# A change to a kernel

A Trainium2 kernel in raw Bass. Each change is traced through the code before it is run; then its result is given, and at the end why.

## The inputs

From the reference program:

~~~python
D_MODEL = 1024
BATCH = 1
SEQ = 256
DEPTH = 2
HGRN_HEADS = 8
HGRN_EXPAND = 128
HGRN_VDIM = 128
HGRN_KEY_WIDTH = HGRN_HEADS * HGRN_EXPAND
HGRN_VAL_WIDTH = HGRN_HEADS * HGRN_VDIM
HGRN_SCALE = HGRN_EXPAND ** -0.5
CHUNK = 64
F_MIN = 1e-6
CONV_CH = D_MODEL
CONV_K = 3
D_FF = 2816
N_EXPERTS = 8
TOP_K = 2
EPS = 1e-6
N_DENSE = (DEPTH + 1) // 2
N_MOE = DEPTH // 2
IN_SPLITS = (HGRN_KEY_WIDTH, HGRN_KEY_WIDTH, HGRN_VAL_WIDTH, HGRN_VAL_WIDTH,
             CONV_CH, CONV_CH, CONV_CH, D_MODEL, D_MODEL)
IN_WIDTH = sum(IN_SPLITS)
HEAD_DIM = 64
ROT_DIM = HEAD_DIM // 4
ROPE_THETA = 500000.0
Q_BLOCK = 128
NEG = -1e30
PLE_DIM = 256
DA_HEADS = 4
DA_QK = DA_HEADS * 2 * HEAD_DIM
DA_VDIM = 2 * HEAD_DIM
DA_WIDTH = DA_HEADS * DA_VDIM
DSA_HEADS = 8
DSA_WIDTH = DSA_HEADS * HEAD_DIM
IDX_HEADS = 8
IDX_DIM = 64
DSA_TOPK_MAX = 256
NSA_GROUPS = 2
NSA_HPG = 4
NSA_HEADS = NSA_GROUPS * NSA_HPG
NSA_WIDTH = NSA_HEADS * HEAD_DIM
KV_C = NSA_GROUPS * HEAD_DIM
CMP_LEN = 32
def setup_inputs(seed=0):
    out = dict(first_inputs(seed))
    for name, value in second_inputs(seed + 1).items():
        if name != "x":
            out[name + "_2"] = value
    return out
def setup_inputs(seed=0):
    import zlib
    import numpy as np
    out = dict(_drawn_inputs(seed))
    spreads = {}
    factors = {'lower_bounds': 4.711,
     'norm_g_2': 3.622,
     'diff_lambda_2': 3.309,
     'diff_subln_g_2': 8.0,
     'cmp_pe_k_2': 8.0,
     'cmp_pe_v_2': 4.64,
     'ple_norm_g_2': 70.36,
     'final_norm_g_2': 22.705}
    for name, (base, spread) in spreads.items():
        noise = np.random.default_rng([zlib.crc32(name.encode()), seed]).standard_normal(out[name].shape)
        drawn = base * np.exp(spread * noise) if base else spread * noise
        out[name] = __import__('jax').numpy.asarray(drawn.astype(out[name].dtype))
    for name, factor in factors.items():
        out[name] = (out[name] * factor).astype(out[name].dtype)
    return out
~~~

## The kernel

This version passes the check below. Parts that the changes do not touch are left out, as marked.

~~~python
import math
from contextlib import ExitStack
import numpy as np
import concourse.bass as bass
from concourse import mybir
F32 = mybir.dt.float32
I32 = mybir.dt.int32
ALU = mybir.AluOpType
ACT = mybir.ActivationFunctionType
AX_X = mybir.AxisListType.X
P = 128
T = 256
TH = T // P
D = 1024
KD = D // P
W = 512
# ... lines 17 to 23 left out
EPS = 1e-6
# ... lines 25 to 27 left out
CH = 64
# ... lines 29 to 40 left out
BROAD = 4
# ... lines 42 to 49 left out
NCMP = 15
Z_COLS = 5600
A_Q, A_V, A_G = 0, 1024, 1536
B_Q, B_K, B_V, B_G = 2048, 2560, 2624, 2688
I_Q, I_K, I_W = 3200, 3712, 3776
C_Q, C_KC, C_VC, C_KS, C_VS, C_KW, C_VW = 3784, 4296, 4424, 4552, 4680, 4808, 4936
C_G, C_BG = 5064, 5576
T_AQ, T_AK, T_BQ, T_IQ, T_CQ, T_CR, T_IK, T_KS, T_KW, T_BK = 0, 4, 8, 12, 16, 20, 24, 25, 27, 29
Z_ORDER = (6, 7, 8, 9, 0, 1, 4, 5, 3, 10, 2)
UNITS = (("A", 0, (0, 1)), ("A", 0, (2, 3)), ("A", 1, (0, 1)), ("A", 1, (2, 3)),
# ... lines 60 to 62 left out
N_UNITS = len(UNITS)
INDEX = ((0, (0, 1, 2, 3)), (1, (0, 1)), (1, (2, 3)))
# ... lines 65 to 70 stand in the diff
HALF_COUNT = [0]
for _kind, _qh, _cs in UNITS:
# ... lines 73 to 128 left out
EXPERT_PAGE, EXPERT_PAGES, WHOLE = expert_pages()
# ... lines 130 to 139 left out
UP = order_of_ups()
SPLIT_UP = {key: n for n, key in enumerate(key for key in UP if key[0] != "s")}
# ... lines 142 to 145 left out
class Pages:
    def __init__(self):
        self.slot, self.land, self.free, self.top, self.top_free, self.part, self.split = [], [], [], [], [], [], []
        self.first = {}
# ... lines 150 to 153 left out
    def phase(self, name, count, split=True, slots=NP, tops=tuple(range(TOPS)), whole=(), turn=0):
        n0 = len(self.slot)
        self.first[name] = n0
        places = [(n0 + k) % NP for k in range(NP)] + list(range(NP, slots))
        top_places = sorted(tops, key=lambda u: self.top_emptied[u])
        for k in range(count):
            p, u = places[k % slots], top_places[turn % len(tops)]
            parted = split and k not in whole
# ... lines 162 to 171 left out
    PG = Pages()
# ... lines 173 to 189 left out
def build(nc, A, out):
    ctx = ExitStack()
    with ctx:
# ... lines 193 to 238 left out
        zt = area(0, TH, Z_COLS)
# ... lines 240 to 245 left out
        o_tmp, o_acc = area(26048, W), area(26560, W)
        blocks = area(26048, 2, 16, 2 * NCMP)
        vbd = zt[:, 0, C_Q:C_Q + 256].rearrange("p (c d) -> p c d", d=64)
# ... lines 249 to 255 left out
        sTm, _, bias_r = sb_parts("scoresT", [P, 16, CH], [("gap_scores", [P, 512]), ("bias_r", [P, 3, P])])
# ... lines 257 to 267 left out
        ident_r = ctx.enter_context(nc.sbuf_tensor("ident", [P, P], mybir.dt.float32r))[:]
        caus_r = ctx.enter_context(nc.sbuf_tensor("caus", [P, P], mybir.dt.float32r))[:]
        ident, caus = ident_r.bitcast(F32), caus_r.bitcast(F32)
# ... lines 271 to 289 left out
        nlam = sb("nlam", [P, 2])
# ... lines 291 to 302 left out
        st = sb("st", [P, 16])
        nst = sb("nst", [P, 24])
        eps = nst[:, 23:24]
# ... lines 306 to 318 left out
        kcT = sb("kcT", [P, 2, 16])
        pc = sb("pc", [P, 8, 32])
        pcT = sb("pcT", [P, 2, P])
        lg = sb("lg", [P, 10, 8])
        gate = sb("gate", [P, TH, 8])
        psG = ctx.enter_context(nc.psum_tensor("psG", [P, 2, 2, 512], F32))
        psX = ctx.enter_context(nc.psum_tensor("psX", [P, 4, 512], F32))
        PG = pages_of_program()
        landed = [sem(f"landed{p}") for p in range(SLOTS)]
        S = {n: sem(n) for n in NAMES.split()}
# ... lines 329 to 337 left out
        psXc = psX[:].rearrange("p b (c t) -> p (b c) t", t=T)
        psXs = psX[:, 0:2, :].rearrange("p b (s t) -> p (b s) t", t=CH)
        psG4 = psG[:, 0, :, :].rearrange("p b (c t) -> p (b c) t", t=T)
        hTp = (hT_top, hT_rest)
# ... lines 342 to 347 left out
        pT_ps, av_ps, gate_ps = psG[:, 0], psG[:, 1, 0, :], psG[:, 1, 1, :]
        cmp_h, cmp_hT = av_ps[:, 0:P], av_ps[:, P:P + 64]
        cmp_k = av_ps[:, 192:224].rearrange("p (g m) -> p g m", m=16)
        cmp_v = av_ps[:, 256:384].rearrange("p (g d) -> p g d", d=64)
# ... lines 352 to 354 left out
        def raw(p):
            return ring[:, p, :] if p < NP else AR[:, PAGE * (p - NP):PAGE * (p - NP) + PAGE]
        def rest_of(p):
            return ring_rest[:, p, :] if p < NP else rest_more[:, p - NP, :]
        def top_of(u):
            return tops[:, u, :] if u < TOPS else tops_more[:, u - TOPS, :]
# ... lines 361 to 367 stand in the diff
            return psG[:, 1, n % 2 if job == JOBS - 1 else 1 if job < BROAD - 1 else 0, :]
        def part_of_h(n, q=3):
# ... lines 370 to 385 left out
        b_rests = (b_rest[:, 0:4, :], b_rest[:, 4:8, :], bc_rest)
# ... lines 387 to 402 left out
        def _(sp):
            count = [0]
            def small(dst, src):
                sp.dma_start(dst, src).then_inc(params, 16)
                count[0] += 1
            def load(n, src, cols, pitch=None):
                p = PG.slot[n]
                if PG.free[n]:
                    sp.wait_ge(used, PG.free[n])
                dst = raw(p).rearrange("p (a b) -> p a b", b=pitch or cols)
                sp.dma_start(dst[:, 0:src.shape[1], 0:cols], src).then_inc(landed[p], 16)
# ... lines 414 to 446 left out
            def experts():
                sp.wait_ge(S["which_on"], 1)
# ... lines 449 to 459 left out
                for p in range(DENSE):
# ... lines 461 to 467 left out
                    if i is not None:
                        n, c = divmod(i, CHUNKS)
                        if c == 0:
                            s = POSITION[BROAD + n]
                            if s is None:
                                sp.wait_ge(S["extra_on"], 1)
# ... lines 474 to 484 left out
            def small_loads():
                for n, name in enumerate(("norm_ffn", "norm_g_2", "ple_norm_g_2", "lower_bounds")):
                    sp.dma_start(vector_rows[16 * n + 16:16 * n + 32, :],
                                 A[name].rearrange("l (k p) -> (l k) p", p=P)).then_inc(S["vectors_in"], 16)
                sp.dma_start(vector_rows[80:128, :], A["conv_w"].rearrange("l j (k p) -> (l j k) p", p=P)).then_inc(S["vectors_in"], 16)
# ... lines 490 to 516 left out
            def second_layer(l):
                w = A["w_in_2"][l]
                n = PG.first["in2", l]
                for i, t in enumerate(Z_ORDER):
# ... lines 521 to 527 stand in the diff
                        for g in range(2):
                            sp.dma_start(w2k[:, 64 * g:64 * g + 64], A["cmp_w2_k_2"][l]).then_inc(S["cmp_in"], 16)
                        for m, name in enumerate(("cmp_pe_k_2", "cmp_pe_v_2")):
                            sp.dma_start(pcT[16 * m:16 * m + 16, 0, :],
                                         A[name][l].rearrange("(a r) d -> a (r d)", r=2)).then_inc(S["cmp_in"], 16)
                        sp.dma_start(w2v[:], A["cmp_w2_v_2"][l]).then_inc(S["cmp_in"], 16)
# ... lines 534 to 545 left out
            for h, name in enumerate(("x_in", "x_in_2")):
                sp.dma_start(x[:, h, :], A["x"][0, P * h:P * h + P, :]).then_inc(S[name], 16)
# ... lines 548 to 551 left out
            for h in range(TH):
                sp.wait_ge(S["y_on"], h + 1)
                sp.dma_start(out[0, P * h:P * h + P, :], x[:, h, :]).then_inc(S["out_done"], 16)
            sp.wait_ge(S["out_done"], 32)
        @block.tensor
        def _(pe):
            tiles = [0]
            def page(n):
                pe.wait_ge(landed[PG.slot[n]], PG.land[n])
                return PG.slot[n]
            def norm_T(n, h):
                for g in range(2):
                    pe.wait_ge(S["h_scaled"], 4 * n + 2 * h + g + 1)
                    for k in range(4):
                        mm = pe.transpose(psX[:, 2 * h + g, P * k:P * k + P], htok[:, h, W * g + P * k:W * g + P * k + P], ident)
                    mm.then_inc(S["hT_psum"], 1)
# ... lines 568 to 574 left out
            def upper_part(n, cols):
                pe.wait_ge(S["topped"], PG.part[n])
                return top_of(PG.top[n]).rearrange("p (a b) -> p a b", b=cols)
            def both(n, cols):
                pe.wait_ge(S["parted"], PG.part[n])
                return [v.rearrange("p (a b) -> p a b", b=cols) for v in (top_of(PG.top[n]), rest_of(PG.slot[n]))]
            def by_passes(banks, page_n, n, norm):
                for left, right in ((0, 0), (1, 0), (0, 1)):
                    if right:
                        pe.wait_ge(S["hT_parted"], part_of_h(norm, 2 + n))
                    elif not left:
                        pe.wait_ge(S["hT_topped"], part_of_h(norm, 2 + n))
# ... lines 587 to 593 left out
            def product_of_parts(b, n0, feature_major, cols, mid=None, norm=None):
                for n in range(2):
# ... lines 596 to 602 left out
                    for c in range(4 if feature_major else TH):
                        for kk in range(4):
                            at = 4 * n + kk
                            if feature_major:
                                mm = three(two(psG[:, b, c // 2, T * (c % 2):T * (c % 2) + T]),
                                           [v[:, kk, P * c:P * c + P] for v in w], [v[:, :, at, :] for v in hTp],
                                           at == 0 and c % 2 == 0, at == KD - 1 and c % 2 == 1)
                            else:
                                mm = three(psG[:, b, c, 0:cols], [v[:, c, at, :] for v in hTp],
                                           [v[:, kk, 0:cols] for v in w], at == 0, at == KD - 1)
# ... lines 613 to 630 stand in the diff
            def mixed(b, n0, right, mid=None, half=None):
                def column(c, n, w):
# ... lines 633 to 700 left out
            def state_update(l, c):
# ... lines 702 to 706 left out
                dst = pair_of_banks(1 - c % 2)
# ... lines 708 to 731 left out
            def feed_forward():
# ... lines 733 to 745 left out
                def up_first(w):
                    for left, right in ((0, 0), (1, 0), (0, 1)):
                        for g in range(2):
                            pe.wait_ge(S["hT_parted" if right else "hT_topped"], part_of_h(1, 2 + g))
# ... lines 750 to 800 left out
            def experts():
# ... lines 802 to 809 left out
                def gather(job, g, at):
                    pe.wait_ge(S["s_on"], 2 * job + 2)
                    to = bank(at, "m_gpart" if job < BROAD else "m_gath", 2 * job + g + 1)
# ... lines 813 to 818 left out
                def turn_back(job, at):
                    to = bank(at, "m_st", 2 * job + 2)
                    for h in range(TH):
                        pe.transpose(to[:, P * h:P * h + P], slot_of[:, job % 2, h, :], ident)
                    for h in range(TH):
                        s = POSITION[job]
                        col = gate_x[:, h:h + 1] if s is None else gate_s[:, h, s:s + 1]
                        mm = pe.matmul(to[:, T:T + 1], slot_of[:, job % 2, h, :], col, start=(h == 0), stop=(h == TH - 1))
                    mm.then_inc(S["m_stfull"], 1)
                def scatter(job, n, at):
                    h, q = n // 2, n % 2
                    to = bank(at, "m_xadd", 4 * job + n + 1)
# ... lines 831 to 1037 left out
            def behind(l, i):
                if i == 15:
                    keys_by_token(l, 1)
                if i == 16:
                    state_update(l, 1)
                if i == 17:
                    outputs(l, 0)
            def first_layer(l):
# ... lines 1046 to 1049 left out
                for i, t in enumerate(IN_ORDER):
                    if l == 0 and i == 1:
# ... lines 1052 to 1054 left out
                        pe.transpose(psX[:, 0, 0:P], vector_rows, ident).then_inc(S["vectors_T"], 1)
                    bank_free(l, i)
                    product_of_parts(i % 2, n + 2 * i, not 4 <= t < 8, W, mid=lambda: within(l, i),
                                     norm=None if i else 2 * l)
# ... lines 1059 to 1129 left out
            def index_scores(l, m):
                qh, cs = INDEX[m]
                products_of_heads(TURNS + m, "I", qh, cs, False).then_inc(S["dots_full"], 1)
            def scores(l, n):
                kind, qh, cs = UNITS[n]
# ... lines 1135 to 1147 left out
                else:
# ... lines 1149 to 1151 left out
                    for p in range(2):
                        to = score_bank(turn, p)[:, 0:keys * len(cs)].rearrange("p (c k) -> p c k", k=keys)
# ... lines 1154 to 1159 left out
            def turn_exps(l, n):
                kind, qh, cs = UNITS[n]
                if kind == "C":
                    pe.wait_ge(S["cs_norm"], 2 * l + qh + 1)
                    for p in range(2):
                        mm = pe.transpose(pT_ps[:, 0, P * p:P * p + P], pcf[:, P * p:P * p + P], ident)
                else:
# ... lines 1167 to 1173 stand in the diff
                    else:
                        pe.wait_ge(S["exp_on"], EXP_COUNT[-1] * l + EXP_COUNT[n + 1])
                        for b in range(qh + 1):
                            for i in range(slots):
                                mm = pe.transpose(pT_ps[:, b if qh else i // 4, P * (i % 4):P * (i % 4) + P], sv[:, i, P * b:P * b + P], ident)
                mm.then_inc(S["pT_psum"], 1)
            def values(l, n):
                kind, qh, cs = UNITS[n]
                u = N_UNITS * l + n
                pe.wait_ge(S["pT_act"], u + 1)
                if HALF_COUNT[n + 1] > HALF_COUNT[n]:
# ... lines 1185 to 1192 stand in the diff
                elif kind == "A":
                    for c in range(2):
                        col = A_V + P * cs[c]
                        for b in range(qh + 1):
                            mm = pe.matmul(av_ps[:, P * c:P * c + P], turned(n, 0)[:, 2 * b + c, :], zt[:, b, col:col + P],
                                           start=(b == 0), stop=(b == qh))
                else:
                    wide = 64
                    for p in range(2):
                        for c in cs:
                            col = {"B": B_V, "S": C_VS + 64 * (c // 2), "W": C_VW + 64 * (c // 2)}[kind]
                            i = len(cs) * p + c - cs[0]
                            for b in range(qh + 1):
# ... lines 1206 to 1211 stand in the diff
                if c == 0 and k:
                    pe.wait_ge(S["gates_evac"], 12 * l + k)
                for kk in range(KD):
                    mm = three(two(gate_ps[:, T * c:T * c + T]), [v[:, kk, P * c:P * c + P] for v in w],
                               [v[:, :, kk, :] for v in hTp],
# ... lines 1217 to 1227 left out
            def compress_turned(l):
                pe.wait_ge(S["gelu_on"], 2 * (l + 1))
                pe.transpose(cmp_hT, pcT[0:64, 1, :], ident[0:64, 0:64]).then_inc(S["gT_psum"], 1)
            def compress_out(l):
# ... lines 1232 to 1234 left out
                for g in range(2):
                    mm = pe.matmul(cmp_v[:, g, :], hidc[:, g, :], w2v[:], start=True, stop=True)
                mm.then_inc(S["cmp_out"], 1)
            def second_layer(l):
                norm = 4 + 2 * l
# ... lines 1240 to 1246 stand in the diff
                pe.wait_ge(S["relu_on"], 3 * l + 1)
                index_scores(l, 2)
# ... lines 1249 to 1255 left out
                for n in range(N_UNITS):
                    if n + 1 < N_UNITS:
                        scores(l, n + 1)
                    if n in DOUBLE:
                        gate_tile(l, *divmod(HALVES[n], 2))
# ... lines 1261 to 1276 stand in the diff
                    pe.wait_ge(S["bT_parted"], 3 * l + (1, 3, 3)[b])
                    for t in range(2):
                        n = 2 * b + t
                        free_banks(base + n)
                        if n == 1:
                            pe.wait_ge(S["bT_parted"], 3 * l + 2)
# ... lines 1283 to 1298 left out
                norm = 5 + 2 * l
# ... lines 1300 to 1314 left out
            pe.transpose(psG[:, 0, 0, 0:16], vector_rows[0:16], ident[0:16, 0:16]).then_inc(S["vectors_T"], 1)
# ... lines 1316 to 1320 left out
        def _(act):
            tiles = [0]
            def do(dst, src, func, name, **kw):
                act.activation(dst, src, func, **kw).then_inc(S[name], 1)
            def top(n, cols=W):
                p = PG.slot[n]
                act.wait_ge(landed[p], PG.land[n])
                if PG.top_free[n]:
                    act.wait_ge(used, PG.top_free[n])
# ... lines 1330 to 1350 left out
            def norm(n, turned=True, between=None):
# ... lines 1352 to 1379 left out
            def row(name):
                act.dma_start(frow, A[name].rearrange("(o d) -> o d", o=1).to_broadcast([P, D])).then_inc(S["row_in"], 16)
# ... lines 1382 to 1442 left out
            def behind(l, i):
                z_f = zF[:, 8:16, :]
                if i == 0 and l == 0:
                    lower_bounds()
                if i == 1:
                    act.wait_ge(S["z_act"], 14 * l + 2)
                    do(hd(bF), z_f, ACT.Sigmoid, "f_sig")
                    do(z_f, z_f, ACT.Sigmoid, "z_sig", scale=-1.0)
                if i == 2:
                    act.wait_ge(S["f_ready"], l + 1)
                    do(bF, bF, ACT.Ln, "log_f")
                if i == 3:
                    act.wait_ge(S["z_act"], 14 * l + 4)
                    do(hd(bQ), w_q, ACT.Sigmoid, "q_sig")
                if i == 4:
                    act.wait_ge(S["shifted_q"], l + 1)
                    do(bQ, bQ, ACT.Exp, "exp_q")
                if i in (5, 7, 9, 11):
                    exp_keys(l, (i - 5) // 2)
                if i == 8:
                    act.wait_ge(S["z_dve"], 4 * l + 2)
                    for k in range(KD):
                        do(w_y[:, k, :], w_b[:, k, :], ACT.Copy, "tap_on", scale=cw[:, l, 2, k:k + 1])
                if i == 12:
                    act.wait_ge(S["z_act"], 14 * l + 10)
                    g = zT[:, :, 1024:2048]
                    do(g, g, ACT.Silu, "silu_g")
                if i == 13:
                    act.wait_ge(S["scores_on"], NSUB * l + NSUB)
                    act.activation(bF, bC, ACT.Exp)
                    act.activation(eL, hc(bC)[:, :, CH - 1], ACT.Exp)
                    act.wait_ge(S["shifted_l"], l + 1)
                    do(bK, bK, ACT.Exp, "exp_l")
                if i == 14:
                    act.wait_ge(S["conv_ready"], l + 1)
                    do(c_top, w_y, ACT.Copy, "c_topped")
                if i == 15:
                    for g in range(TH):
                        act.wait_ge(S["klt_psum"], 2 * l + g + 1)
                        do(klt[:, g, :], pair_of_banks(1 - g), ACT.Copy, "klt_sb")
            def feed_forward():
                n = PG.first["ffn"]
                for j in range(STEPS):
# ... lines 1486 to 1491 left out
                    act.activation(sil[:, j % 2, :], psG[:, j % 2, 0, :], ACT.Silu).then_inc(S["silu_on"], 1)
# ... lines 1493 to 1497 left out
            def experts():
                n0 = PG.first["experts"]
                state = [n0]
# ... lines 1501 to 1536 left out
                def gathered(job, g, ps):
                    act.wait_ge(S["m_gfull"], 2 * job + g + 1)
                    to = g_top[:, job % 2] if job < BROAD else g_slim
# ... lines 1540 to 1553 left out
                def top_outcome(j):
# ... lines 1555 to 1558 left out
                    for q in range(2):
                        do(y_parts[j % 2][0][:, W * q:W * q + W], psX[:, 2 * (j % 2) + q, :], ACT.Copy, "m_ytop",
# ... lines 1561 to 1566 stand in the diff
                gathered(0, 1, slim_out)
                for j in range(BROAD):
                    for c in range(CHUNKS):
                        ahead(expert_page("t", j, c, 0) + ups_end(c))
# ... lines 1571 to 1606 left out
            def first_layer(l):
# ... lines 1608 to 1643 left out
                if l:
                    act.dma_start(grow, A["norm_ffn"][1:2, :].to_broadcast([P, D])).then_inc(S["grow_in"], 16)
# ... lines 1646 to 1665 left out
            def index_relu(l, m):
                qh, cs = INDEX[m]
# ... lines 1668 to 1696 left out
            def softmax(l, n):
                kind, qh, cs = UNITS[n]
# ... lines 1699 to 1703 left out
                if u >= 2:
                    act.wait_ge(S["pT_psum"], u - 1)
                    act.wait_ge(S["av_read"], u - 1)
                act.wait_ge(S["max_on"], (N_UNITS - 2) * l + n + 1 - (n > 6) - (n > 11))
                sv = exps(n, 2 * len(cs), keys)
# ... lines 1709 to 1713 left out
            def turned_read(l, n):
                kind, qh, cs = UNITS[n]
                u = N_UNITS * l + n
                act.wait_ge(S["pT_psum"], u + 1)
                if u >= 2:
                    act.wait_ge(S["av_full"], u - 1)
                if kind == "C":
                    do(pcT[:], pT_ps[:, 0, 0:T].rearrange("p (a q) -> p a q", a=2), ACT.Copy, "pT_act")
# ... lines 1722 to 1732 stand in the diff
                m = PG.first["merge", l]
                base = tiles[0]
                widths = [min(W, Z_COLS - W * t) for t in Z_ORDER]
                read_parts(PG.first["in2", l], 11, lambda i, b: (zt[:, :, W * Z_ORDER[i]:W * Z_ORDER[i] + widths[i]], psG[:, b, :, 0:widths[i]]),
# ... lines 1737 to 1745 left out
                top(m + 2)
                for n in range(N_UNITS):
# ... lines 1748 to 1760 stand in the diff
                    if n == 9:
                        act.wait_ge(S["var_on"], l + 1)
# ... lines 1763 to 1771 stand in the diff
                        do(pT_top, psX[:, 0, :].rearrange("p (k t) -> p k t", k=2), ACT.Copy, "pT2_topped")
                    do(zm[:, 8 * b:8 * b + 8, :], zm[:, 8 * b:8 * b + 8, :], ACT.Sigmoid, "gates_sig")
# ... lines 1774 to 1793 left out
            act.dma_start(vector_rows[0:16, :], A["norm_mix"].rearrange("l (k p) -> (l k) p", p=P)).then_inc(S["first_in"], 16)
# ... lines 1795 to 1800 left out
        def _(pool):
            n_of = {}
            def step(ins, name="pool_step"):
                ins.then_inc(S[name], 1)
                n_of[name] = n_of.get(name, 0) + 1
                pool.wait_ge(S[name], n_of[name])
# ... lines 1807 to 1830 left out
        def _(dve):
            n_of = {}
            tiles = [0]
            def go(ins, name="dve_step"):
                ins.then_inc(S[name], 1)
                n_of[name] = n_of.get(name, 0) + 1
            def own(name="dve_step"):
                dve.wait_ge(S[name], n_of[name])
            def step(ins, name="dve_step"):
                go(ins, name)
                own(name)
# ... lines 1842 to 1874 left out
            def norm(n, gain, add):
# ... lines 1876 to 1928 left out
            def last_norm(add):
                for h in range(TH):
# ... lines 1931 to 1937 left out
                    go(dve.scalar_tensor_tensor(out=x[:, h, :], in0=x[:, h, :], scalar=nst[:, 7 + h:8 + h], in1=frow,
                                                op0=ALU.mult, op1=ALU.mult), "y_on")
            def rest(n, cols=W):
                p = PG.slot[n]
# ... lines 1942 to 1947 stand in the diff
                    if after and k % 2:
                        after(k // 2 - 1)
# ... lines 1950 to 1959 left out
            def lower_bounds():
# ... lines 1961 to 1963 left out
                B = lambda i: lbt[:, i, :]
# ... lines 1965 to 2036 left out
            def behind(l, i):
# ... lines 2038 to 2100 left out
            gated = zT[:, :, 1024:2048].rearrange("p g (h d) -> p g h d", d=P)
            def state(l, c):
# ... lines 2103 to 2113 left out
            def normed_outputs(l, g):
                dve.wait_ge(S["o_squares"], 2 * l + g + 1)
# ... lines 2116 to 2126 left out
            def feed_forward():
                n = PG.first["ffn"]
                for j in range(STEPS):
# ... lines 2130 to 2139 left out
                    dve.tensor_tensor(hid_rest[:, j % 2].rearrange("p k t -> p (k t)"), hid[:, j % 2, :], top.bitcast(F32),
                                      ALU.subtract).then_inc(S["hid_parted"], 1)
# ... lines 2142 to 2162 left out
                    go(dve.tensor_scalar(slot_of[:, job % 2, h, :], count1 if job < BROAD else count_twice, at, None, ALU.is_equal), "s_on")
            def experts():
# ... lines 2165 to 2171 stand in the diff
                def ups_end(c):
                    return 2 if BLOCKS[c] == 4 else 1
                def hidden_dense(p):
                    ahead(expert_page("d", p, 1) + 1)
# ... lines 2176 to 2214 left out
                def add(job, n):
# ... lines 2216 to 2219 left out
                    to = x[:, h, W * q:W * q + W]
                    go(dve.tensor_tensor(to, aside_bank(job, n), to, ALU.add), "m_xadd")
                def add_first():
                    dve.wait_ge(used, expert_page("d", STEPS - 1, 2) + 1)
                    own("m_xadd")
                    for n in range(4):
                        h, q = n // 2, n % 2
                        to = x[:, h, W * q:W * q + W]
# ... lines 2228 to 2230 left out
                def add_second(k):
# ... lines 2232 to 2234 left out
                    else:
                        dve.wait_ge(used, n0 + EXPERT_PAGES)
# ... lines 2237 to 2292 left out
                two_norms_scaled(0)
                add_second(2)
# ... lines 2295 to 2302 stand in the diff
                one_norm(1)
            def constants_of_routing():
# ... lines 2305 to 2350 left out
            def gates():
# ... lines 2352 to 2356 left out
                above, left = lg[:, 5:7, :], lg[:, 2:4, :]
# ... lines 2358 to 2444 left out
            def index(l, m):
                qh, cs = INDEX[m]
# ... lines 2447 to 2475 left out
            def maxima(l, n):
                kind, qh, cs = UNITS[n]
                turn, keys = TURNS + 3 + n, P * (qh + 1)
                dve.wait_ge(S["scores_full"], N_UNITS * l + n + 1)
# ... lines 2480 to 2506 left out
            def turned_read(l, n):
                u = N_UNITS * l + n
                if HALF_COUNT[n + 1] > HALF_COUNT[n]:
                    dve.wait_ge(S["pT_psum"], u + 1)
                    if u >= 2:
                        dve.wait_ge(S["av_full"], u - 1)
                    step(dve.tensor_copy(turned(n, 1), pT_ps[:, 1, :].rearrange("p (s q) -> p s q", q=P)), "pT_dve")
            def mix_maps(l, n):
                qh = UNITS[n][1]
# ... lines 2516 to 2543 stand in the diff
                step(dve.reciprocal(rden[:, 0:2 * k], den[:, n % 2, 0:2 * k]))
                r = rden[:, 0:2 * k].rearrange("p (q c) -> p q c", q=2)
# ... lines 2546 to 2548 left out
                dve.wait_ge(S["av_full"], N_UNITS * l + n + 1)
# ... lines 2550 to 2553 left out
                    step(dve.tensor_tensor(acc, o, rb, ALU.mult), "av_read")
                    return
                step(dve.tensor_tensor(tmp, o, rb, ALU.mult), "av_read")
                if kind == "B":
                    gated = zt[:, qh, B_G + P * cs[0]:B_G + P * cs[0] + P * k]
# ... lines 2559 to 2562 left out
                if kind == "C":
                    gated = zt[:, qh, C_G:C_G + W]
# ... lines 2565 to 2569 left out
            def after_tile(l, i, base):
# ... lines 2571 to 2595 left out
                if i == 7:
                    rope(by_head(zt, B_Q, 9), 9)
# ... lines 2598 to 2603 stand in the diff
                        dve.wait_ge(S["ple_gate"], 3 * l + 1)
                        v = plg[:, :, 0:W]
# ... lines 2606 to 2617 left out
            def second_layer(l):
# ... lines 2619 to 2639 left out
                own()
                step(dve.memset(vbd, 0.0), "hidc_on")
                best(0, 6, 8)
                bias(0)
# ... lines 2644 to 2655 stand in the diff
                    if n == 1:
                        rest(m + 3)
# ... lines 2658 to 2661 left out
                    if k and n not in DOUBLE:
                        rest(m + k + 1)
                    if n < 3:
# ... lines 2665 to 2670 stand in the diff
                        best(1, *ROUNDS[n])
                    if n == 11:
# ... lines 2673 to 2681 stand in the diff
                        dve.wait_ge(S["dev_on"], l + 1)
                        step(dve.reciprocal(lg[:, 7, :], lg[:, 6, :]))
                        step(dve.tensor_tensor(heads_of_a, heads_of_a,
# ... lines 2685 to 2694 stand in the diff
                    m, g = zm[:, 0:8, :][:, f, :], zm[:, 8 * b:8 * b + 8, :][:, f, :]
                    dve.wait_ge(S["gates_sig"], 3 * l + b + 1)
# ... lines 2697 to 2760 left out
~~~

## The check

Each version is built for the chip and then run in the instruction-level simulator with its race detector on. The run must end, and the outputs must be finite and agree with the reference within bounds. A version can fail by a data race, a semaphore race, a deadlock, NaN or inf, wrong values, a read of memory that it has not written, or a refusal by the build. The simulator fills memory that was never written with NaN and refuses most reads of bytes that still belong to an earlier tile. The race detector takes semaphore waits and drains, with what follows from them, as order. Queue order serves between TensorE's matmuls and transposes, except in the row-tile case below; on another engine it does not order a compute instruction's write after an earlier compute instruction's read, whatever the distance. It also counts as data races, when nothing orders them, two engines on one PSUM bank and 32-partition quadrant, reads included; two matmuls from different row tiles of one tiling mode into one bank and quadrant; and two Pool instructions in which different Q7 cores both read or both write the same 16 partitions, the cores being counted from each operand's start partition. A wait on an engine's compute instruction covers its earlier compute instructions. Most reads of SBUF or PSUM bytes last written under another tensor's name are refused, padding included.

## Change 1, to the kernel above

~~~diff
--- before.py
+++ after.py
@@ -65,6 +65,7 @@
 TURNS = 9
 PAIR_OF_STEP = {0: 1, 2: 2, 3: 3, 5: 4, 6: 5, 7: 6, 9: 7, 10: 8, 12: 9, 13: 10, 14: 11}
 DOUBLE = (0, 3, 6, 7, 10, 13, 14)
+BRANCHES = (0, 2, 1)
 ROUNDS = {5: (0, 1), 6: (1, 2), 7: (2, 4), 8: (4, 6), 10: (6, 8)}
 HALVES = [n + sum(d < n for d in DOUBLE) + 2 for n in range(N_UNITS)]
 EXP_COUNT = [0]
@@ -361,7 +362,9 @@
         def expert_page(*key):
             return PG.first["experts"] + EXPERT_PAGE[key]
         def lead(n):
-            return 2 + sum(n >= expert_page("t", j, c, 0) for j, c in ((1, 0), (1, 1), (1, 2)))
+            return 2 - first_chunk(n) + sum(n >= expert_page("t", j, c, 0) for j, c in ((1, 0), (1, 1), (1, 2)))
+        def first_chunk(n):
+            return n <= expert_page("t", 0, 1, 0)
         def slim_width(i):
             return 64 * BLOCKS[i % CHUNKS]
         def aside_bank(job, n):
@@ -521,7 +524,7 @@
                     project(n + 2 * i, w, W * t, min(W, Z_COLS - W * t))
                     if i == 4:
                         if l:
-                            sp.wait_ge(S["cmp_sb"], 2 * l)
+                            sp.wait_ge(S["cmp_sb"], 5 * l)
                             sp.wait_ge(S["av_read"], N_UNITS * l)
                         else:
                             sp.wait_ge(S["x_ready"], x_count(4, 2))
@@ -613,18 +616,20 @@
                     mm.then_inc(used, 1)
                     if mid and n == 0:
                         mid()
-            def tile_by_halves(norm, n0, to, behind=None, first=None):
+            def tile_by_halves(norm, n0, to, behind=None, first=None, pages_last=False):
                 for h in range(TH):
                     for g in range(2):
-                        w = both(n0 + g, W)
-                        for left, right in ((0, 0), (0, 1), (1, 0)):
+                        for left, right in ((0, 0), (1, 0), (0, 1)) if pages_last else ((0, 0), (0, 1), (1, 0)):
                             pe.wait_ge(S["hT_parted" if left else "hT_topped"], part_of_h(norm, 2 * h + g))
+                            if right and pages_last and h == 0 and g == 1:
+                                behind()
+                            w = both(n0 + g, W)[1] if right else upper_part(n0 + g, W)
                             for kk in range(4):
-                                mm = pe.matmul(to(h), hTp[left][:, h, 4 * g + kk, :], w[right][:, kk, :],
-                                               start=g == 0 and kk == 0 and left == right == 0, stop=g == 1 and kk == 3 and left == 1)
+                                mm = pe.matmul(to(h), hTp[left][:, h, 4 * g + kk, :], w[:, kk, :], start=g == 0 and kk == 0 and left == right == 0,
+                                               stop=g == 1 and kk == 3 and (right if pages_last else left) == 1)
                         if h:
                             mm.then_inc(used, 1)
-                        elif g == 0 and behind:
+                        elif g == 0 and behind and not pages_last:
                             behind()
                         elif g == 1 and first:
                             mm.then_inc(S[first], 1)
@@ -1167,7 +1172,7 @@
                     slots = 2 * len(cs)
                     sv = exps(n, slots, P * (qh + 1))
                     if kind == "A":
-                        pe.wait_ge(S["maps_mixed"], 4 * l + n + 1)
+                        pe.wait_ge(S["maps_mixed"], 2 * (4 * l + n + 1))
                         for b in range(qh + 1):
                             for c in range(2):
                                 mm = pe.transpose(pT_ps[:, 0, T * b + P * c:T * b + P * c + P], sv[:, c, P * b:P * b + P], ident)
@@ -1185,8 +1190,10 @@
                     pe.wait_ge(S["pT_dve"], HALF_COUNT[-1] * l + HALF_COUNT[n + 1])
                 if n:
                     pe.wait_ge(S["av_read"], u)
+                    if UNITS[n - 1][0] == "A":
+                        pe.wait_ge(S["o_squares"], 4 + 8 * l + 2 * n)
                 else:
-                    pe.wait_ge(S["cmp_sb"], 2 * (l + 1))
+                    pe.wait_ge(S["cmp_sb"], 5 * (l + 1))
                 if kind == "C":
                     for p in range(2):
                         mm = pe.matmul(av_ps[:, T * p:T * p + T], pcT[:, p, :], vbd.rearrange("p c d -> p (c d)"), start=True, stop=True)
@@ -1206,6 +1213,14 @@
                                 mm = pe.matmul(av_ps[:, wide * i:wide * i + wide], turned(n, b if qh else i // 4)[:, i % 4, :],
                                                zt[:, b, col:col + wide], start=(b == 0), stop=(b == qh))
                 mm.then_inc(S["av_full"], 1)
+            def turn_branch(l, b):
+                pe.wait_ge(S["branch_on"], 2 * l + (2 if b == 1 else 1))
+                for c in range(4):
+                    for h in range(TH):
+                        dst = psXc[:, 4 * b + c, :] if b < 2 else psG4[:, c, :]
+                        col = (A_G, B_G, C_G)[b] + P * c
+                        mm = pe.transpose(dst[:, P * h:P * h + P], zt[:, h, col:col + P], ident)
+                mm.then_inc(S["bT_psum"], 1)
             def gate_tile(l, k, c):
                 n = PG.first["merge", l] + k
                 w = both(n, T)
@@ -1240,7 +1255,7 @@
                 norm_T(norm, 0)
                 free_banks(tiles[0])
                 b = tiles[0] % 2
-                tile_by_halves(norm, PG.first["in2", l], lambda h: psG[:, b, h, :], behind=lambda: norm_T(norm, 1))
+                tile_by_halves(norm, PG.first["in2", l], lambda h: psG[:, b, h, :], behind=lambda: norm_T(norm, 1), pages_last=l == 0)
                 tiles[0] += 1
                 run_parts(PG.first["in2", l] + 2, 10, False, [min(W, Z_COLS - W * t) for t in Z_ORDER[1:]],
                           after=lambda i: groups_after(l, i + 1))
@@ -1261,16 +1276,11 @@
                     if n == 0:
                         compress_out(l)
                     turn_exps(l, n)
+                    if n == N_UNITS - 1:
+                        turn_branch(l, 0)
                     gate_tile(l, *divmod(HALVES[n] + (n in DOUBLE), 2))
                     values(l, n)
-                for b in (0, 2, 1):
-                    pe.wait_ge(S["branch_on"], 2 * l + (2 if b == 1 else 1))
-                    for c in range(4):
-                        for h in range(TH):
-                            dst = psXc[:, 4 * b + c, :] if b < 2 else psG4[:, c, :]
-                            mm = pe.transpose(dst[:, P * h:P * h + P], zt[:, h, (A_G, B_G, C_G)[b] + P * c:
-                                                                          (A_G, B_G, C_G)[b] + P * c + P], ident)
-                    mm.then_inc(S["bT_psum"], 1)
+                turn_branch(l, 2), turn_branch(l, 1)
                 base = tiles[0]
                 pe.wait_ge(S["gates_evac"], 12 * (l + 1))
                 for b in range(3):
@@ -1561,6 +1571,7 @@
                            scale=gslot[:, j % 2:j % 2 + 1])
                 act.wait_ge(S["top_diff"], 1)
                 do(lg[:, 4, 0:2], lg[:, 9, 0:2], ACT.Exp, "top_exp")
+                act.activation(nst[:, 21:22], eps, ACT.Silu)
                 gathered(0, 0, slim_ps)
                 top(n0)
                 state[0] += 1
@@ -1722,11 +1733,21 @@
                 else:
                     slots = 2 if (kind, qh) == ("A", 0) else 4
                     do(turned(n, 0)[:, 0:slots, :], pT_ps[:, 0, 0:P * slots].rearrange("p (s q) -> p s q", q=P), ACT.Copy, "pT_act")
+            def squares_of_maps(l, n):
+                _, qh, cs = UNITS[n]
+                act.wait_ge(S["av_full"], N_UNITS * l + n + 1)
+                for c in range(2):
+                    do(o_tmp[:, P * c:P * c + P], av_ps[:, P * c:P * c + P], ACT.Square, "o_squares",
+                       accum_out=lg[:, 9, 4 * qh + cs[c]:4 * qh + cs[c] + 1])
             def gates_read(l, k):
                 act.wait_ge(used, PG.first["merge", l] + k + 1)
                 if k in (6, 8):
                     act.wait_ge(S["index_on"], 4 * l + (1 if k == 6 else 3))
                 do(zm[:, 2 * k:2 * k + 2, :], gate_ps.rearrange("p (c t) -> p c t", t=T), ACT.Copy, "gates_evac")
+            def branch_tops(l, i):
+                b = BRANCHES[i]
+                act.wait_ge(S["bT_psum"], 3 * l + i + 1)
+                do(b_top[:, 4 * b:4 * b + 4, :], psXc[:, 4 * b:4 * b + 4, :] if b < 2 else psG4, ACT.Copy, "bT_topped")
             def second_layer(l):
                 if l == 0:
                     two_norms()
@@ -1748,13 +1769,21 @@
                     turned_read(l, n)
                     if n + 1 < N_UNITS:
                         softmax(l, n + 1)
+                    if n == 0:
+                        act.wait_ge(S["cmp_out"], l + 1)
+                        do(kcT[:, :, 0:NCMP], cmp_k[:, :, 0:NCMP], ACT.Copy, "cmp_sb")
+                        for c in range(4):
+                            do(vbd[32 * c:32 * c + 32, c, :], cmp_v[32 * c:32 * c + 32, c // 2, :], ACT.Copy, "cmp_sb")
                     k = PAIR_OF_STEP.get(n)
                     if n == N_UNITS - 1:
+                        branch_tops(l, 0)
                         top(m + k + 2)
                     if k:
                         gates_read(l, k)
                     if k and n < N_UNITS - 1:
                         top(m + k + 2)
+                    if UNITS[n][0] == "A":
+                        squares_of_maps(l, n)
                     if n == 6:
                         act.wait_ge(S["av_full"], N_UNITS * l + 4)
                         act.dma_start(PL, A["p_2"][l, 0].rearrange("(h p) d -> p h d", p=P)).then_inc(S["p_in"], 16)
@@ -1763,9 +1792,7 @@
                         do(lg[:, 6, :], lg[:, 5, :], ACT.Sqrt, "dev_on")
                 act.wait_ge(S["gates_evac"], 12 * (l + 1))
                 up, out2 = PG.first["up", l], PG.first["out2", l]
-                for i, b in enumerate((0, 2, 1)):
-                    act.wait_ge(S["bT_psum"], 3 * l + i + 1)
-                    do(b_top[:, 4 * b:4 * b + 4, :], psXc[:, 4 * b:4 * b + 4, :] if b < 2 else psG4, ACT.Copy, "bT_topped")
+                branch_tops(l, 1), branch_tops(l, 2)
                 for b in range(3):
                     if b == 2:
                         act.wait_ge(S["pT2_psum"], l + 1)
@@ -1942,6 +1969,11 @@
                 dve.wait_ge(S["topped"], PG.part[n])
                 dve.tensor_tensor(part_of_page(rest_of(p), cols), part_of_page(raw(p), cols),
                                   part_of_page(top_of(PG.top[n]).bitcast(F32), cols), ALU.subtract).then_inc(S["parted"], 1)
+            def rest_half(n, k):
+                p, v = PG.slot[n], slice(1024 * k, 1024 * k + 1024)
+                dve.wait_ge(S["topped"], PG.part[n])
+                go(dve.tensor_tensor(rest_of(p)[:, v], raw(p)[:, v], top_of(PG.top[n])[:, v].bitcast(F32), ALU.subtract),
+                   "parted" if k else "dve_step")
             def rests(n, pages, more, widths=None, after=None):
                 for k in range(2, pages + 2 * more):
                     rest(n + k, cols=widths[k // 2] if widths and k < pages else W)
@@ -2165,7 +2197,7 @@
                 n0 = PG.first["experts"]
                 state = [n0]
                 def ahead(n):
-                    while state[0] < min(n + lead(n), n0 + EXPERT_PAGES) and max(PG.top_free[state[0]], PG.free[state[0]]) < n:
+                    while state[0] < min(n + lead(n) - first_chunk(n), n0 + EXPERT_PAGES) and max(PG.top_free[state[0]], PG.free[state[0]]) < n:
                         if PG.split[state[0]]:
                             rest(state[0])
                         state[0] += 1
@@ -2295,8 +2327,9 @@
                 by_feature(4, 4, 0)
                 parts(4, 0)
                 two_norms(1)
-                rest(PG.first["in2", 0] + 1)
+                rest_half(PG.first["in2", 0] + 1, 0)
                 two_norms_scaled(1)
+                rest_half(PG.first["in2", 0] + 1, 1)
                 by_feature(4, 4, 1)
                 parts(4, 1)
                 one_norm(0)
@@ -2516,28 +2549,21 @@
                 dve.wait_ge(S["exp_on"], EXP_COUNT[-1] * l + EXP_COUNT[n + 1])
                 sv, r = exps(n, 4, P * (qh + 1)), rden[:, 0:4]
                 step(dve.reciprocal(r, den[:, n % 2, 0:4]))
-                step(dve.tensor_scalar(r[:, 2:4], r[:, 2:4], nlam[:, l:l + 1], None, ALU.mult))
                 for c in range(2):
-                    go(dve.tensor_scalar(sv[:, 2 + c, :], sv[:, 2 + c, :], r[:, 2 + c:3 + c], None, ALU.mult))
+                    go(dve.tensor_scalar(sv[:, 2 + c, :], sv[:, 2 + c, :], r[:, 2 + c:3 + c], nlam[:, l:l + 1], ALU.mult, ALU.mult))
                 own()
                 for c in range(2):
                     go(dve.scalar_tensor_tensor(out=sv[:, c, :], in0=sv[:, c, :], scalar=r[:, c:c + 1], in1=sv[:, 2 + c, :],
-                                                op0=ALU.mult, op1=ALU.add))
-                own()
-                step(dve.tensor_copy(st[:, 10:11], eps), "maps_mixed")
+                                                op0=ALU.mult, op1=ALU.add), "maps_mixed")
             def outcome(l, n):
                 kind, qh, cs = UNITS[n]
                 k = len(cs)
                 if kind == "A":
-                    o, t = av_ps[:, 0:T].rearrange("p (c d) -> p c d", d=P), o_tmp[:, 0:T].rearrange("p (c d) -> p c d", d=P)
+                    o = av_ps[:, 0:T].rearrange("p (c d) -> p c d", d=P)
                     gated = zt[:, qh, A_G + P * cs[0]:A_G + P * cs[0] + T].rearrange("p (c d) -> p c d", d=P)
                     dve.wait_ge(S["branch_gates"], 4 * l + 4)
                     dve.wait_ge(S["av_full"], N_UNITS * l + n + 1)
-                    go(dve.tensor_copy(t, o))
-                    go(dve.tensor_tensor(gated, gated, o, ALU.mult))
-                    own()
-                    step(dve.tensor_tensor(t, t, o, ALU.mult), "av_read")
-                    step(dve.tensor_reduce(lg[:, 9, 4 * qh + cs[0]:4 * qh + cs[0] + 2], t, AX_X, ALU.add))
+                    step(dve.tensor_tensor(gated, gated, o, ALU.mult), "av_read")
                     return
                 if kind != "C":
                     dve.wait_ge(S["exp_on"], EXP_COUNT[-1] * l + EXP_COUNT[n + 1])
@@ -2598,6 +2624,11 @@
                     twice(5, B_K)
                     own()
                     step(dve.tensor_copy(st[:, 10:11], eps), "rope_on")
+            def branch_rests(l, i):
+                b = BRANCHES[i]
+                dve.wait_ge(S["bT_topped"], 3 * l + i + 1)
+                go(dve.tensor_tensor(b_rests[b], psXc[:, 4 * b:4 * b + 4, :] if b < 2 else psG4,
+                                     b_top[:, 4 * b:4 * b + 4, :].bitcast(F32), ALU.subtract), "bT_parted")
             def ple_of(l):
                 def add(k):
                     if k == 0:
@@ -2644,12 +2675,6 @@
                 maxima(l, 1)
                 mix_maps(l, 0)
                 rest(m + 2)
-                dve.wait_ge(S["cmp_out"], l + 1)
-                step(dve.tensor_copy(kcT[:, :, 0:NCMP], cmp_k[:, :, 0:NCMP]), "cmp_sb")
-                for c in range(4):
-                    go(dve.tensor_copy(vbd[32 * c:32 * c + 32, c, :], cmp_v[32 * c:32 * c + 32, c // 2, :]))
-                own()
-                step(dve.tensor_copy(st[:, 10:11], eps), "cmp_sb")
                 for n in range(N_UNITS):
                     if 0 < n < N_UNITS - 1:
                         maxima(l, n + 1)
@@ -2665,6 +2690,7 @@
                         mix_maps(l, n + 1)
                     if n == N_UNITS - 1:
                         rest(m + 13)
+                        branch_rests(l, 0)
                     if n + 1 < N_UNITS and UNITS[n + 1][0] == "C":
                         compressed_norm(l, UNITS[n + 1][1], n + 1)
                     if n in ROUNDS:
@@ -2673,9 +2699,10 @@
                         bias(1)
                     outcome(l, n)
                     if n == 3:
-                        step(dve.tensor_scalar(lg[:, 5, :], lg[:, 9, :], 1.0 / P, EPS, ALU.mult, ALU.add), "var_on")
                         index(l, 1)
                     if n == 4:
+                        dve.wait_ge(S["o_squares"], 4 + 8 * l + 8)
+                        step(dve.tensor_scalar(lg[:, 5, :], lg[:, 9, :], 1.0 / P, EPS, ALU.mult, ALU.add), "var_on")
                         index(l, 2)
                         step(dve.tensor_tensor(heads_of_a, heads_of_a, bc(sg2[:, l, :].unsqueeze(1).unsqueeze(1), TH, 4, P), ALU.mult))
                     if n == 11:
@@ -2685,10 +2712,7 @@
                                                bc(lg[:, 7, :].rearrange("p (h c) -> p h c", h=TH).unsqueeze(3), TH, 4, P), ALU.mult),
                              "branch_on")
                 step(dve.tensor_copy(st[:, 10:11], eps), "branch_on")
-                for i, b in enumerate((0, 2, 1)):
-                    dve.wait_ge(S["bT_topped"], 3 * l + i + 1)
-                    go(dve.tensor_tensor(b_rests[b], psXc[:, 4 * b:4 * b + 4, :] if b < 2 else psG4,
-                                         b_top[:, 4 * b:4 * b + 4, :].bitcast(F32), ALU.subtract), "bT_parted")
+                branch_rests(l, 1), branch_rests(l, 2)
                 up, out2 = PG.first["up", l], PG.first["out2", l]
                 def up_read(n, ps, f):
                     b = n // 2
~~~

### Trace

1. Hunks in order.
- a. `BRANCHES = (0, 2, 1)`.
- b. `lead` drops by one for early expert pages (`first_chunk`).
- c. SP wait `cmp_sb` 2l → 5l.
- d. `tile_by_halves` gains `pages_last`; waits `topped`/`parted` per pass; `behind` moves.
- e. PE wait `maps_mixed` doubled.
- f. `values`: new wait on `o_squares`; `cmp_sb` 5(l+1).
- g, i. `turn_branch`; branch 0 moves into step n=14 (psX banks 0, 1).
- h. `pages_last=l == 0`.
- j. Extra ACT Silu into `nst[:, 21:22]`.
- k. ACT `squares_of_maps` reads `av_ps`, writes `o_tmp`, accumulates into `lg[:, 9]`; `branch_tops`.
- l, m. ACT takes the `kcT`/`vbd` copies; calls to k.
- n, p. DVE `rest_half`.
- o. DVE `ahead` shortened further.
- q. `mix_maps` fused, increments `maps_mixed` twice; `outcome` for kind A keeps one read of `av_ps`.
- r–v. `branch_rests`; DVE copies removed; `var_on` moves to n=4 behind an `o_squares` wait.

2. `maps_mixed`. Each of the four A units now increments twice. PE waits `2 * (4 * l + n + 1)`: l=0 gives 2, 4, 6, 8; l=1, n=3 gives 16. The transposes read `sv[:, c]`, c=0,1, written by exactly those two instructions. The `own()` between the scaling and the add is kept. Both pointer scalars, `r` and `nlam`, come from `sb` tensors; whether they share a dtype lies in the left-out definition. Counts agree.

3. `cmp_sb`. ACT increments once for `kcT` and four times for `vbd`: five per layer. PE `values(l, 0)` waits 5 then 10; SP waits 5 at l=1. All from one engine. The copies start at partitions 0, 32, 64, 96 on both sides. ACT reading PSUM and writing SBUF is legal. `cmp_k` and `cmp_v` lie in `av_ps`, and PE overwrites that bank only after `cmp_sb`. Is the ACT write to `vbd` ordered after DVE's `memset(vbd, 0.0)` with "hidc_on"? ACT waits `cmp_out`, raised by `compress_out`, whose waits are left out. Not decided here. Whether a PE wait on `cmp_sb` for `kcT` stands in `scores` is likewise not printed.

4. `o_squares` counts. The base of 4 comes from the first layers (`2 * l + g + 1`, up to 4). Each A unit adds two. PE at n=1, l=0 waits 4+0+2=6, the squares of unit 0; n=4 waits 12; l=1, n=4 waits 20. DVE at n=4 waits 12 and 20. Deadlock question: ACT step n runs `turned_read(n)`, `softmax(n+1)`, `gates_read`, then squares waiting `av_full` n+1. PE step n is `turn_exps(n)`, `gate_tile`, `values(n)`, and `values(n)` needs `pT_act` n+1 and squares of n-1, both earlier on ACT. `softmax(l, n+1)` waits `av_read` u-1, for an earlier unit. No cycle in printed lines. The base assumes all first layers precede the second ones, which the call order (left out) must give.

5. Readers of `av_ps` for an A unit. `av_ps = psG[:, 1, 0, :]` is one 2 KiB bank on all 128 partitions. PE `values(l, 0)` writes `av_ps[:, 0:256]` and does `mm.then_inc(S["av_full"], 1)`, value 1.
- DVE `outcome(0, 0)`: `dve.wait_ge(S["av_full"], 1)`, then `tensor_tensor(gated, gated, o, ALU.mult)` with `o = av_ps[:, 0:T]`.
- ACT `squares_of_maps(0, 0)`: `act.wait_ge(S["av_full"], 1)`, then two Square activations reading `av_ps[:, 0:128]` and `av_ps[:, 128:256]`.
Both engines are released by the same increment and read the same bank and quadrants. Before the change only DVE read it.

6. Does anything put ACT's read after DVE's? ACT's waits up to the squares of unit n: `turned_read` waits `pT_psum` u+1 and `av_full` u-1; `softmax(l, n+1)` waits `av_read` at (u+1)-1 = u, which for u+1 ≥ 2 is DVE's read of unit u-1, not u. At n=0, l=0 that wait is skipped. `max_on` for unit n+1 comes from `maxima(l, n+1)`, which DVE issues before `outcome(l, n)` (for n=0, before the loop). `cmp_out` precedes `values(0)`. `gates_read` at n=0 (k=1) waits `used` for a `gate_tile`. `top(m + k + 2)` waits `used` at `PG.top_free`, a page consumed by a PE gate tile. Could PE's wait on `av_read` n+1 pass on through that? It occurs in `values(n+1)`, which now also waits on the squares of unit n, so any PE instruction after it cannot be awaited before those squares without a deadlock. For n=1, `PAIR_OF_STEP` has no entry, so neither call happens. ACT's read is therefore not after DVE's.

7. Does anything put DVE's read after ACT's? `outcome` waits `branch_gates` 4l+4 and `av_full` only. DVE's only new `o_squares` wait is at n=4. Earlier DVE waits in step n: `mix_maps(l, n+1)` waits `exp_on` from `softmax(n+1)`, and `rest` waits `topped`; both come from ACT instructions issued before the squares of unit n (`top(m + k + 2)` stands above `squares_of_maps`). A wait on an engine's compute instruction covers its earlier compute instructions, not later ones. A few lines of the DVE loop are left out, but the printed DVE waits reach no ACT instruction behind the squares. The two reads are unordered. The Trainium skill, "PSUM — Partial Sum Buffer", states that a ScalarE read and a VectorE read on one bank and quadrant raise `PSUM_COLLISION`, even on disjoint columns, and the check counts this as a data race. It arises at l=0, n=0, independent of timing.

8. `o_tmp`. ACT writes `o_tmp[:, 0:256]`, which overlaps `blocks` at 26048. Consecutive units rewrite it on ACT with no wait on `o_squares` itself, though `av_full` for unit n follows PE's wait on the squares of n-1, which orders them. DVE's later use as `tmp` at n=5 follows `av_full` 6, after PE's wait for 12. Closed.

9. `tile_by_halves` with `pages_last`. Order (0,0), (1,0), (0,1); start on the first matmul only; stop on right=1, kk=3, g=1. `behind()` fires at h=0, g=1 before the last pass, so `norm_T(norm, 1)` is issued before h=1 waits `hT_topped`. DVE's `parted` for page 1 now follows `two_norms_scaled(1)` and precedes `by_feature(4, 4, 1)`, so no cycle: `norm_T` needs `h_scaled`, not `parted`. `rest_half` covers columns 0:1024 and 1024:2048, four k-blocks of 512; the second increment covers the first.

10. Branch 0 moved early. `turn_branch(l, 0)` waits `branch_on` 2l+1, raised at n=11. It writes psX banks 0, 1 after `turn_exps(14)`, which waits `exp_on` of unit 14, so ACT's score reads are done; DVE's `maxima` precede that `exp` through `max_on`. `branch_rests` waits `bT_topped`, keeping ACT and DVE apart on psX. Counts 3l+1..3l+3 keep their order.

11. Lesser hunks. The Silu writes `nst[:, 21]`; other users of that column are left out. The shorter `lead` only delays `top` and `rest`; whether page 0..j of the experts still arrives in time depends on left-out `ahead` calls, a possible deadlock that the printed lines do not show.

12. Weighing. The semaphore counts agree. The expert lookahead and `nst[:, 21]` come earlier in the program but are only possible faults resting on unseen lines. The unordered ACT and DVE reads of bank `psG[:, 1, 0]` in steps 5–7 hold on every schedule. Forecast: a data race on that PSUM bank at the first A unit.

Verdict before the run: it fails with a data race (chance of passing: 10 in 100).

### Result

The version failed with a data race.

~~~text
PsumBankConflict: PSUM bank conflict (core 0): Activation READ(psG) and the earlier DVE READ(psG) both use PSUM bank 2, partitions 0-31, and nothing orders them: the earlier instruction is DVE instruction #1114 and engine Activation is only synchronized with DVE instructions through #1107.
Prior Instruction I-24192 : DVE TensorTensor wait:S[av_full]>=1 out=[dt.float32@arena_set+1536:[[27136, 128], [1, 256]]] in=[dt.float32@arena_set+1536:[[27136, 128], [1, 256]], dt.float32@psG_set+1024:[[2048, 128], [1, 256]]] op=AluOpType.mult  update:S[av_read]++1
Current Instruction I-21098 : ACT Activation wait:S[av_full]>=1 out=[dt.float32@arena_set+26048:[[27136, 128], [1, 128]], dt.float32@lg_set+72:[[80, 128], [1, 1]]] in=[dt.float32@psG_set+1024:[[2048, 128], [1, 128]], 0, 1, 0] func=ActivationFunctionType.Square  update:S[o_squares]++1
~~~

## Trying a fix

Steps 5 to 7 found this. ACT I-21098, the Square of `squares_of_maps`, and DVE I-24192, the multiply of `outcome`, both wait av_full>=1 and read psG bank 2. ACT is synchronized only through DVE #1107, not #1114. A repair can supply one order; av_read already marks DVE's read.

~~~diff
--- before.py
+++ after.py
@@ -1736,5 +1736,5 @@
             def squares_of_maps(l, n):
                 _, qh, cs = UNITS[n]
-                act.wait_ge(S["av_full"], N_UNITS * l + n + 1)
+                act.wait_ge(S["av_read"], N_UNITS * l + n + 1)
                 for c in range(2):
                     do(o_tmp[:, P * c:P * c + P], av_ps[:, P * c:P * c + P], ACT.Square, "o_squares",
~~~

Each outcome raises `av_read` once, so count 15l+n+1 puts the squares after DVE's read and, through its own wait, after PE's products. DVE's read of unit n needs from ACT only the exponentials and tops issued above the squares, so no cycle shows. PE's wait on `o_squares` keeps the next `av_read` increment behind this wait. Left-out expert lookahead and `cmp_sb` users remain the main risk of a second, hidden fault. Chance of passing: 77 in 100.

The patched version passed the check.

The run confirms that the two reads are now ordered and that the new wait causes no deadlock; nothing was run on a chip. The patch cures the fault and keeps the squares on ACT; they now follow DVE's read of the same unit, and ACT's later instructions stand behind that wait. The forecast's "needs from ACT only the exponentials and tops" goes too far: `outcome` also waits for `S["branch_gates"]`, whose increments stand in left-out lines, so that part was a guess.

## Why change 1 failed

Two engines may not use one PSUM bank and 32-partition quadrant at once, reads included. The rule stands in the check's text and in the Trainium skill, "PSUM — Partial Sum Buffer". Before the change, `outcome` read the bank and formed the squares on DVE alone, so no second engine read it at that point. A chip would be harmed whenever the reads overlap: the page reports status 1004 and mostly wrong read data (not run here).

The trace in hindsight. Steps 5 to 7 decided it, and they hold.

Steps 2, 3, 4, 7 and 11 rested partly on left-out lines. The message settles the gap in step 7: no hidden wait orders the two reads. The patched version differs from the failing one in a single wait, so it keeps the shorter `lead`, the Silu into `nst[:, 21:22]`, the ACT copies into `vbd` and the `o_squares` base of 4; those doubts are not faults under the check. Their behaviour on a chip is not run.

To carry over. When a change moves part of a PSUM evacuation to a second engine, check that the two readers of each bank and quadrant are ordered against each other. Waiting on the same producer semaphore does not order them; one reader must be ordered after the other's read, for instance by waiting on its increment.
